# A change to a kernel

A Trainium2 kernel in Tile. Each change is traced through the code before it is run; then its result is given, and at the end why.

## The inputs

From the reference program:

~~~python
D_MODEL = 1024
BATCH = 1
SEQ = 512
DEPTH = 2
NUM_MIXERS = 4
RMS_EPS = 1e-6
ROPE_THETA = 500000.0
ATTN_BLOCK = 128
SSM_D_INNER = 2 * D_MODEL
SSM_HEAD_DIM = 64
SSM_N_HEADS = SSM_D_INNER // SSM_HEAD_DIM
SSM_D_STATE = 128
SSM_N_GROUPS = 8
SSM_CONV = 4
SSM_CHUNK = 128
SSM_BC_DIM = SSM_N_GROUPS * SSM_D_STATE
SSM_CONV_DIM = SSM_D_INNER + 2 * SSM_BC_DIM
SSM_IN_COLS = SSM_D_INNER + SSM_CONV_DIM + SSM_N_HEADS
SSM_DT_MIN = 0.001
SSM_DT_MAX = 0.1
MLA_N_HEADS = 16
MLA_Q_LORA = 3 * D_MODEL // 8
MLA_KV_LORA = D_MODEL // 4
MLA_NOPE_DIM = 128
MLA_ROPE_DIM = 64
MLA_V_DIM = 128
MLA_QK_DIM = MLA_NOPE_DIM + MLA_ROPE_DIM
MLA_WIDTH = MLA_N_HEADS * MLA_V_DIM
MLA_IN_COLS = MLA_Q_LORA + MLA_KV_LORA + MLA_ROPE_DIM + MLA_WIDTH
FOX_N_HEADS = 16
FOX_HEAD_DIM = 128
FOX_WIDTH = FOX_N_HEADS * FOX_HEAD_DIM
FOX_IN_COLS = 3 * FOX_WIDTH + FOX_N_HEADS + FOX_WIDTH
FOX_F_BIAS_MEAN = 3.0
DIL_CONFIGS = ((128, 1), (512, 4), (2048, 16))
DIL_N_HEADS = 8
~~~

The reference program's inputs, by name, type and shape:

~~~text
x: float32 [1, 512, 1024]
norm_w: float32 [2, 1024]
final_norm_w: float32 [1024]
ssm_in_w: float32 [1, 1024, 6176]
ssm_conv_w: float32 [1, 4, 4096]
ssm_conv_b: float32 [1, 4096]
ssm_dt_bias: float32 [1, 32]
ssm_A_log: float32 [1, 32]
ssm_D: float32 [1, 32]
ssm_norm_w: float32 [1, 2048]
ssm_out_w: float32 [1, 2048, 1024]
mla_in_w: float32 [1, 1024, 2752]
mla_q_norm_w: float32 [1, 384]
mla_kv_norm_w: float32 [1, 256]
mla_uq_w: float32 [1, 384, 3072]
mla_ukv_w: float32 [1, 256, 4096]
mla_out_w: float32 [1, 2048, 1024]
fox_in_w: float32 [0, 1024, 8208]
fox_f_bias: float32 [0, 16]
fox_out_w: float32 [0, 2048, 1024]
dil_in_w: float32 [0, 1024, 10240]
dil_out_w: float32 [0, 1024, 1024]
~~~

## The kernel

This version passes the check below. Parts that the changes do not touch are left out, as marked.

~~~python
# ... lines 1 to 3 stand in the diff
import concourse.bass as bass
import concourse.tile as tile
from concourse import mybir
F32 = mybir.dt.float32
F32R = mybir.dt.float32r
AF = mybir.ActivationFunctionType
ALU = mybir.AluOpType
P = 128
T = 512
D = 1024
KD = D // P
NCH = T // P
EPS = 1e-6
NG = 8
NH = 32
MH = 16
QL, KVL = 384, 256
SCALE = 192.0 ** -0.5
C_CW, C_CB, C_NW0, C_NW1, C_FW, C_SNW, C_D, C_QW, C_KW = 0, 128, 160, 168, 176, 184, 200, 216, 219
C_N = 221
K_ID, K_TRIU, K_SLOW, K_ONES, K_MASK, K_COS, K_SIN = 0, 128, 256, 384, 512, 1024, 1536
# ... lines 25 to 31 stand in the diff
        self.n = 0
    def nm(self, s):
        self.n += 1
        return f"{s}_{self.n}"
    def build(self):
        tc, nc, ctx = self.tc, self.nc, self.ctx
# ... lines 38 to 45 stand in the diff
        self.res = pool("res", 8)
        self.dram = pool("dram", 1, space=bass.MemoryType.DRAM)
        const = self.const
        self.xs = []
# ... lines 50 to 57 stand in the diff
        self.ones = self.con[:, K_ONES:K_ONES + P]
        self.phase, self.group, self.before, self.head = "", [], [], None
        self.wq = []
        self.wpos = self.wload = 0
        self.wraws = []
        self.wready = {}
# ... lines 64 to 71 stand in the diff
            self.wq.append(("w", U_M1 + i))
        self.wq += [("w", U_MZ + i) for i in range(4)] + [("ua", 0), ("ub", 0), ("uc", 0), ("w", U_MZ + 4)]
        out = [("w", U_OUT1 + i) for i in range(16)]
        for h in range(14):
            j = h // 2 + 1
# ... lines 77 to 82 stand in the diff
            self.ps, self.wk = ps, wk
            self.ssm()
        with tc.tile_pool(name="ps_m", bufs=1, space=bass.MemoryType.PSUM) as ps, \
                tc.tile_pool(name="mla", bufs=2) as wk:
# ... lines 87 to 93 left out
    def E(self, out, in_, func, **k):
        if self.phase != "E":
            pre = self.nc.scalar.preload_act_table_set("natural_log_exp_and_others")
            self.link(pre, self.group)
            self.phase, self.group, self.head = "E", [pre], pre
        i = self.nc.scalar.activation(out, in_, func, **k)
        self.link(i, [self.head])
        self.group.append(i)
        return i
    def S(self, out, in_, **k):
        if self.phase != "S":
            self.before = self.group
            self.phase, self.group = "S", []
        i = self.nc.scalar.activation(out, in_, AF.Silu, **k)
# ... lines 108 to 121 stand in the diff
        return self.wready.pop(key)
    def prefetch(self, want):
        while self.wload < min(want + 1, len(self.wq)):
            self.wraws.append(self.load_weight(*self.wq[self.wload]))
            self.wload += 1
        while self.wpos < min(want, len(self.wq)):
            self.wready[self.wq[self.wpos]] = self.split_weight(self.wraws.pop(0), 2 if self.wpos == 0 else 1)
            self.wpos += 1
    def load_weight(self, kind, idx):
        n = {"w": 1024, "ua": 1024, "ub": 640, "uc": 512}[kind]
        raw = self.wraw.tile([P, n], F32, tag="raw", name=self.nm("raw"))
        parts = 2 if self.wload == 0 else 1
        for i in range(parts):
            s = slice(i * n // parts, (i + 1) * n // parts)
            self.nc.sync.dma_start(raw[:, s], self.t[kind][idx, :, s])
        return raw
    def split_weight(self, raw, parts):
        nc = self.nc
        n = raw.shape[1]
        hi = self.whi.tile([P, n], F32R, tag="hi", name=self.nm("whi"))
        lo = self.wlo.tile([P, n], F32R, tag="lo", name=self.nm("wlo"))
        for i in range(parts):
            s = slice(i * n // parts, (i + 1) * n // parts)
            nc.scalar.copy(hi[:, s], raw[:, s])
            nc.vector.tensor_tensor(lo[:, s], raw[:, s], hi[:, s].bitcast(F32), op=ALU.subtract)
# ... lines 147 to 165 stand in the diff
    def split(self, src, tagp, pool, n=T, tag=None):
        nc = self.nc
        hi = pool.tile([P, n], F32R, tag=tagp + "h", name=self.nm(tagp + "h"))
        lo = pool.tile([P, n], F32R, tag=tagp + "l", name=self.nm(tagp + "l"))
        nc.scalar.copy(hi[:], src)
        nc.vector.tensor_tensor(lo[:], src, hi[:].bitcast(F32), op=ALU.subtract)
        return hi, lo
    def rstd_of(self, pssum, n):
# ... lines 174 to 177 left out
        self.E(r0[:], pssum, AF.Ln, scale=1.0 / n)
        self.E(r0[:], r0[:], AF.Exp, scale=-0.5)
# ... lines 180 to 191 left out
    def sumsq(self, tiles, n, pstag):
        nc = self.nc
        acc = None
        for x in tiles:
            sq = self.nrm.tile([P, T], F32, tag="sq", name=self.nm("sq"), bufs=1)
            nc.scalar.activation(sq[:], x, AF.Square)
            if acc is None:
                acc = self.nrm.tile([P, T], F32, tag="sqa", name=self.nm("sqa"))
# ... lines 200 to 202 left out
        hi = self.nrm.tile([P, T], F32R, tag="r0", name=self.nm("sqh"))
        lo = self.nrm.tile([P, T], F32R, tag="rt", name=self.nm("sql"))
        nc.scalar.copy(hi[:], acc[:])
        nc.vector.tensor_tensor(lo[:], acc[:], hi[:].bitcast(F32), op=ALU.subtract)
        ps = self.ps.tile([P, T], F32, tag=pstag, name=self.nm("pssq"), bufs=self.bufs[pstag])
# ... lines 208 to 210 left out
    def ssm(self):
        tc, nc, t, wk = self.tc, self.nc, self.t, self.wk
        self.epst = {}
        self.st = {}
        self.bufs = {"aux": 3, "yd": 1, "yo": 1, "mm": 3}
        aux = lambda: self.ps.tile([P, T], F32, tag="aux", name=self.nm("aux"), bufs=3)
        col = lambda i: self.cols[:, i:i + 1]
# ... lines 218 to 220 left out
            x = self.res.tile([P, T], F32, tag="res", name=self.nm("x"))
# ... lines 222 to 227 left out
        wdt = wk.tile([P, KD, NH], F32, name="wdt", bufs=1)
        nc.sync.dma_start(wdt[:], t["wdt"])
        nc.sync.dma_start(self.con[:], t["con"][:, :K_MASK])
        nc.sync.dma_start(self.rows[:], t["rows"])
        self.onesr = self.const.tile([P, P], F32R, name="onesr")
        nc.vector.tensor_copy(self.onesr[:], self.ones)
        vh, vl = [], []
        for k in range(KD):
            a = self.o16.tile([P, T], F32R, tag="o", name=self.nm("vh"))
            b = self.o16.tile([P, T], F32R, tag="o", name=self.nm("vl"))
            nc.scalar.activation(a[:], self.xs[k][:], AF.Copy, scale=col(C_NW0 + k))
            nc.vector.scalar_tensor_tensor(b[:], self.xs[k][:], col(C_NW0 + k), a[:].bitcast(F32), op0=ALU.mult,
                                           op1=ALU.subtract)
            vh.append(a)
            vl.append(b)
# ... lines 243 to 290 stand in the diff
        for k in range(8):
# ... lines 292 to 309 stand in the diff
        for i in (0, 2):
            nc.scalar.copy(w4[:, :, i, :], wdt[:])
            nc.vector.tensor_tensor(w4[:, :, i + 1, :], wdt[:], w4[:, :, i, :].bitcast(F32), op=ALU.subtract)
        ps = aux()
        for k in range(KD):
            lhs = w4[:, k].rearrange("p a b -> p (a b)")
            nc.tensor.matmul(ps[:], lhs, vh[k][:], start=k == 0, stop=False)
# ... lines 317 to 333 stand in the diff
        z3 = z[:].rearrange("p (c h) -> p c h", c=NCH)
        v.tensor_tensor(z3, d1[:, :, 0, :], d1[:, :, 1, :], op=ALU.add)
        v.tensor_tensor(z3, z3, self.rows[:, None, 0:NH].to_broadcast(sh), op=ALU.add)
        e = small("de")
# ... lines 338 to 341 left out
        self.E(e[:], e[:], AF.Exp, scale=-1.0)
        v.tensor_scalar(y[:], e[:], 2.0, None, op0=ALU.add)
        v.reciprocal(y[:], y[:])
        v.tensor_tensor(y[:], y[:], e[:], op=ALU.mult)
        v.tensor_tensor(e[:], y[:], y[:], op=ALU.mult)
        v.tensor_scalar(q[:], e[:], 2.0 / 15, 2.0 / 13, op0=ALU.mult, op1=ALU.add)
        for n in (11, 9, 7, 5, 3, 1):
            v.tensor_tensor(q[:], q[:], e[:], op=ALU.mult)
            v.tensor_scalar(q[:], q[:], 2.0 / n, None, op0=ALU.add)
        v.tensor_tensor(q[:], q[:], y[:], op=ALU.mult)
        v.scalar_tensor_tensor(dt[:], z[:], 0.0, q[:], op0=ALU.max, op1=ALU.add)
        self.dt = dt
        nea = small("nea", NH)
        self.E(nea[:], self.rows[:, NH:2 * NH], AF.Exp)
        a4 = wk.tile([P, NCH, 4, NH], F32, name="a4", tag="u", bufs=2)
        for i in range(4):
            v.scalar_tensor_tensor(a4[:, :, i, :], dt[:].rearrange("p (c h) -> p c h", c=NCH), -1.0,
# ... lines 359 to 366 stand in the diff
                             start=True, stop=True)
        acT = wk.tile([P, T], F32, name="acT", tag="u", bufs=2)
        eac = wk.tile([P, T], F32, name="eac", tag="u2", bufs=1)
        nc.vector.tensor_copy(acT[:], pa[:])
        self.E(eac[:], acT[:], AF.Exp)
        self.ac_d = self.dram.tile([NH, T], F32, name="ac_d")
# ... lines 373 to 380 stand in the diff
        self.ac = small("ac")
        v.tensor_copy(self.ac[:].rearrange("p (c h) -> p c h", c=NCH),
                      pq[:].rearrange("p (c a h) -> p c a h", c=NCH, a=4)[:, :, 0, :])
        pd = aux()
# ... lines 385 to 387 left out
        self.E(de[:], pd[:, :2 * P], AF.Exp)
        self.dend = de[:, :P]
        self.dtot = de[:, P:]
# ... lines 391 to 425 stand in the diff
            self.S(o[:], o[:])
    def lexp(self, g):
        nc, wk, v = self.nc, self.wk, self.nc.vector
        ac3 = self.ac[:].rearrange("p (c h) -> p c h", c=NCH)
        Ls = []
        for h in range(4):
            hh = 4 * g + h
            L = wk.tile([P, T], F32, tag="L", name=self.nm("L"), bufs=4)
            nc.sync.dma_start(L[:], self.ac_d[hh:hh + 1, :].to_broadcast([P, T]))
            for c in range(NCH):
                s = slice(c * P, (c + 1) * P)
                v.tensor_scalar(L[:, s], L[:, s], ac3[:, c, hh:hh + 1], 0.0, op0=ALU.subtract, op1=ALU.min)
# ... lines 438 to 526 stand in the diff
        for j, y in enumerate(ys):
            self.nc.vector.scalar_tensor_tensor(y[:], y[:], self.cols[:, C_SNW + 2 * g + j:C_SNW + 2 * g + j + 1], r[:],
                                                op0=ALU.mult, op1=ALU.mult)
        return ys
    def bank(self, name):
        return self.ps.tile([P, T], F32, tag="b", name=self.nm(name), bufs=8)
    def mla(self):
        tc, nc, t, wk = self.tc, self.nc, self.t, self.wk
        v = nc.vector
        self.bufs = {"b": 8}
        col = lambda i: self.cols[:, i:i + 1]
        con = wk.tile([P, K_N - K_MASK], F32, name="con2", bufs=1)
        nc.sync.dma_start(con[:], t["con"][:, K_MASK:])
        self.mask, self.cosT, self.sinT = con[:, 0:T], con[:, T:2 * T], con[:, 2 * T:3 * T]
        hd = self.dram.tile([NCH, P, D], F32, name="hd")
        vh, vl = [], []
        for k in range(KD):
            h = self.h[k]
            a = self.act.tile([P, T], F32R, tag="ah", name=self.nm("vh"))
# ... lines 546 to 552 left out
        for i in range(6):
# ... lines 554 to 559 left out
            if i >= 2:
                c = i - 2
                for n in range(2):
                    pt = self.bank("pt")
# ... lines 564 to 581 left out
        lo, hi = slice(0, 64), slice(64, 128)
        zt = []
        F = [{} for _ in range(8)]
        def zgemm(i):
            w = self.weight("w", U_MZ + i)
            ps = self.bank("mm")
            yield from self.gemm(ps[:], w, vh, vl, KD)
            z = self.o16.tile([P, T], F32, tag="o", name=self.nm("z"))
            v.tensor_tensor(z[:], ps[:], r1[:], op=ALU.mult)
            zt.append(z)
            yield 8 * 0.216
# ... lines 593 to 595 left out
        def front_a(j):
# ... lines 597 to 600 left out
            raw = wk.tile([P, T], F32, tag="rraw", name=self.nm("rraw"), bufs=1)
# ... lines 602 to 619 left out
        def front_b(j):
# ... lines 621 to 632 left out
            for half in range(2):
                ps = self.bank("mm")
                for c2 in range(2):
                    c = 2 * half + c2
                    s = slice(c * P, (c + 1) * P)
                    seq = []
                    for k in range(2):
                        wc = slice(k * 256, k * 256 + 256)
                        seq += [(kh[k][:, s], wh[:, wc]), (kh[k][:, s], wl[:, wc]), (kl[k][:, s], wh[:, wc])]
                    for i, (a, b) in enumerate(seq):
                        nc.tensor.matmul(ps[:, c2 * 256:(c2 + 1) * 256], a, b, start=i == 0, stop=i == 5)
                va = wk.tile([P, T], F32R, tag="va", name=self.nm("va"), bufs=3)
                vb = wk.tile([P, T], F32R, tag="vb", name=self.nm("vb"), bufs=3)
                nc.scalar.copy(va[:], ps[:])
                v.tensor_tensor(vb[:], ps[:], va[:].bitcast(F32), op=ALU.subtract)
# ... lines 648 to 707 stand in the diff
        self.hh = []
        hd2 = hd
        def out0():
            yield from self.out_tok(zt, 0, hd2)
        def norm(tiles, n, cw):
            pss = self.sumsq([x[:] for x in tiles], n, "b")
            r = self.rstd_of(pss, n)
            hs, ls = [], []
            for i, x in enumerate(tiles):
                v.scalar_tensor_tensor(x[:], x[:], col(cw + i), r[:], op0=ALU.mult, op1=ALU.mult)
                a = wk.tile([P, T], F32R, tag="ch", name=self.nm("ch"), bufs=5)
                b = wk.tile([P, T], F32R, tag="cl", name=self.nm("cl"), bufs=5)
                nc.scalar.copy(a[:], x[:])
                v.tensor_tensor(b[:], x[:], a[:].bitcast(F32), op=ALU.subtract)
# ... lines 722 to 724 left out
        outg = out0()
        self.run(zgemm(0))
        qh, ql = norm(cq[:3], QL, C_QW)
        self.run(zgemm(1))
        kh, kl = norm(cq[3:5], KVL, C_KW)
        self.run(zgemm(2))
        kr = rope(cq[5])
        k1 = wk.tile([P, T], F32R, name="k1", bufs=1)
        k2 = wk.tile([P, T], F32R, name="k2", bufs=1)
        lo, hi = slice(0, 64), slice(64, 128)
        nc.scalar.copy(k1[lo, :], kr[lo, :])
        nc.scalar.copy(k2[hi, :], kr[hi, :])
        v.tensor_tensor(k2[lo, :], kr[lo, :], k1[lo, :].bitcast(F32), op=ALU.subtract)
        v.tensor_tensor(k1[hi, :], kr[hi, :], k2[hi, :].bitcast(F32), op=ALU.subtract)
        self.run(zgemm(3))
# ... lines 740 to 746 stand in the diff
            feed, cost = [], 0.0
            j = h // 2 + 1
            if h < 14:
                feed.append(front_a(j) if h % 2 == 0 else front_b(j))
                cost += 5.2 if h % 2 == 0 else 5.9
# ... lines 752 to 762 stand in the diff
        hs, ls = [], []
        for k in range(8):
            a, b = self.split(o[8 * half + k][:], "a", self.act)
            hs.append(a)
# ... lines 767 to 773 stand in the diff
        else:
            self.fw = [wk.tile([P, T], F32, tag=g, name=self.nm("fw"), bufs=1) for g in ("rraw", "rsw")]
            for n in range(2):
                nc.sync.dma_start(self.fw[n][:], t["fw"][:, n * T:(n + 1) * T])
            ss = [wk.tile([P, 8], F32, name=f"ss{c}", bufs=1) for c in range(NCH)]
            e = wk.tile([P, 1], F32, name="epsd", bufs=1)
            v.memset(e[:], EPS)
        def step(ps, c, w, n, ks, start, stop):
            hi, lo = w
            s = slice(c * P, (c + 1) * P)
            seq = []
            for q, k in enumerate(ks):
                m = slice(q * T, (q + 1) * T)
                seq += [(hs[k][:, s], hi[:, m]), (ls[k][:, s], hi[:, m]), (hs[k][:, s], lo[:, m])]
            for i, (a, b) in enumerate(seq):
                nc.tensor.matmul(ps[:], a, b, start=start and i == 0, stop=stop and i == 5)
        def done(ps, c, n):
# ... lines 791 to 795 left out
            st = ss[c]
# ... lines 797 to 811 left out
        for n in range(2):
            ps = [self.bank("ot") for _ in range(NCH)]
            base = U_OUT1 + 8 * half + 4 * n
            last = half == 1 and n == 1
            for u in range(2 if last else 4):
                w = self.weight("w", base + u)
                for c in range(NCH):
                    step(ps[c], c, w, n, (2 * u, 2 * u + 1), u == 0, u == 3)
                    yield 1.3
                    if u == 3:
                        done(ps[c], c, n)
            if last:
                w2, w3 = self.weight("w", base + 2), self.weight("w", base + 3)
                for c in range(NCH):
                    step(ps[c], c, w2, n, (4, 5), False, False)
                    step(ps[c], c, w3, n, (6, 7), False, True)
# ... lines 828 to 834 stand in the diff
    con = np.zeros((P, K_N), np.float32)
    con[:, K_ID:K_ID + P] = np.eye(P)
    con[:, K_TRIU:K_TRIU + P] = i[:, None] <= i[None, :]
# ... lines 838 to 846 left out
def _layout(x, norm_w, final_norm_w, ssm_in_w, ssm_conv_w, ssm_conv_b, ssm_dt_bias, ssm_A_log, ssm_D,
# ... lines 848 to 865 left out
    flat = lambda v: v.reshape(8, P, -1)
# ... lines 867 to 874 left out
    cols = np.concatenate([cw, c(ssm_conv_b[0]), c(norm_w[0]), c(norm_w[1]), c(final_norm_w), c(ssm_norm_w[0]),
# ... lines 876 to 878 left out
    wdt = win[:, 6144:].reshape(KD, P, NH).transpose(1, 0, 2)
# ... lines 880 to 896 left out
~~~

## The check

Each version is built for the chip and then run in the instruction-level simulator with its race detector on. The run must end, and the outputs must be finite and agree with the reference within bounds. A version can fail by a data race, a semaphore race, a deadlock, NaN or inf, wrong values, a read of memory that it has not written, or a refusal by the build. The simulator fills memory that was never written with NaN and refuses most reads of bytes that still belong to an earlier tile. Tile gives a tile its slot at its first write; tiles of one tag take their slots in the order in which the code first writes them, while other ready work may be reordered; a deadlock over slots is found when the kernel is built. The race detector takes semaphore waits and drains, with what follows from them, as order. Queue order serves between TensorE's matmuls and transposes, except in the row-tile case below; on another engine it does not order a compute instruction's write after an earlier compute instruction's read, whatever the distance. It also counts as data races, when nothing orders them, two engines on one PSUM bank and 32-partition quadrant, reads included; two matmuls from different row tiles of one tiling mode into one bank and quadrant; and two Pool instructions in which different Q7 cores both read or both write the same 16 partitions, the cores being counted from each operand's start partition. A wait on an engine's compute instruction covers its earlier compute instructions. Most reads of SBUF or PSUM bytes last written under another tensor's name are refused, padding included.

## Change 1, to the kernel above

~~~diff
--- before.py
+++ after.py
@@ -1,3 +1,4 @@
+import functools
 import itertools
 from contextlib import ExitStack
 import numpy as np
@@ -25,7 +26,91 @@
 K_N = 2048
 U_IN, U_OUT0, U_M1, U_MZ, U_OUT1 = 0, 48, 64, 70, 86
 U_TOK = True
+SC = (0.0, 0.1, 0.25, 0.4)
+TU = (0.08, 0.2, 0.38, 0.55)
+PR = (0.3, 0.48, 0.65, 0.8)
 U_N = 102
+class SSD:
+    def __init__(self, net, g, L, ys):
+        self.net, self.nc, self.wk, self.g, self.L, self.ys = net, net.nc, net.wk, g, L, ys
+        self.st = net.st.pop(g)
+        tri = lambda ap: ap.rearrange("p (c h) -> p c h", c=NCH)
+        self.dt, self.dend, self.dtot = tri(net.dt[:]), tri(net.dend), tri(net.dtot)
+        self.xw = self.wk.tile([P, 3, 4, 64], F32, tag="xw", name=net.nm("xw"), bufs=1)
+        self.xdt = []
+    def cb(self):
+        nc, net, wk, v = self.nc, self.net, self.wk, self.nc.vector
+        B, C = self.st["B"], self.st["C"]
+        ch = lambda ap: ap.rearrange("p (c s) -> p c s", c=NCH)
+        pb = net.ssd_aux()
+        for c in range(3):
+            s = slice(c * P, (c + 1) * P)
+            nc.tensor.transpose(pb[:, s], B[:, s], net.ident)
+        self.BT = wk.tile([P, 3 * P], F32, tag="BT", name=net.nm("BT"), bufs=1)
+        nc.scalar.copy(self.BT[:], pb[:, :3 * P])
+        pc = net.ssd_aux()
+        for c in range(NCH):
+            s = slice(c * P, (c + 1) * P)
+            nc.tensor.matmul(pc[:, s], B[:, s], C[:, s], start=True, stop=True)
+        cb = wk.tile([P, T], F32, tag="cb", name=net.nm("cb"), bufs=2)
+        v.tensor_tensor(ch(cb[:]), ch(pc[:]), net.triu[:, None, :].to_broadcast([P, NCH, P]), op=ALU.mult)
+        for L in self.L:
+            v.tensor_tensor(L[:], L[:], cb[:], op=ALU.mult)
+    def x(self, j):
+        nc, net, wk, v = self.nc, self.net, self.wk, self.nc.vector
+        x = self.st[f"x{j}"]
+        px = net.ssd_aux()
+        for c in range(NCH):
+            s = slice(c * P, (c + 1) * P)
+            nc.tensor.transpose(px[:, s], x[:, s], net.ident)
+        h0 = 4 * self.g + 2 * j
+        xp = wk.tile([P, NCH, 2, 64], F32, tag="xdt", name=net.nm("xdt"), bufs=2)
+        v.tensor_tensor(xp[:], px[:].rearrange("p (c h d) -> p c h d", c=NCH, h=2),
+                        self.dt[:, :, h0:h0 + 2].unsqueeze(3).to_broadcast([P, NCH, 2, 64]), op=ALU.mult)
+        v.tensor_tensor(self.xw[:, :, 2 * j:2 * j + 2, :], xp[:, :3],
+                        self.dend[:, :3, h0:h0 + 2].unsqueeze(3).to_broadcast([P, 3, 2, 64]), op=ALU.mult)
+        self.xdt.append(xp)
+    def states(self):
+        nc, net, wk, v = self.nc, self.net, self.wk, self.nc.vector
+        ps = [net.ssd_aux(), net.ssd_aux()]
+        flat = lambda ap: ap.rearrange("p a b -> p (a b)")
+        self.S = []
+        for c in range(3):
+            pp = ps[c // 2][:, (c % 2) * 256:(c % 2) * 256 + 256]
+            nc.tensor.matmul(pp, self.BT[:, c * P:(c + 1) * P], flat(self.xw[:, c]), start=True, stop=True)
+            s = wk.tile([P, 4, 64], F32, tag=f"S{c}", name=net.nm("S"), bufs=1)
+            if c == 0:
+                nc.scalar.copy(flat(s[:]), pp)
+            else:
+                d = self.dtot[:, c, 4 * self.g:4 * self.g + 4].unsqueeze(2).to_broadcast([P, 4, 64])
+                v.tensor_tensor(s[:], self.S[-1][:], d, op=ALU.mult)
+                v.tensor_tensor(flat(s[:]), pp, flat(s[:]), op=ALU.add)
+            self.S.append(s)
+    def y(self, j):
+        nc, net, wk, v, g = self.nc, self.net, self.wk, self.nc.vector, self.g
+        C = self.st["C"]
+        yd = net.ps.tile([P, T], F32, tag="yd", name=net.nm("yd"), bufs=1)
+        yo = net.ps.tile([P, T], F32, tag="yo", name=net.nm("yo"), bufs=1)
+        E = wk.tile([P, T], F32, tag="E", name=net.nm("E"), bufs=2)
+        h0 = 4 * g + 2 * j
+        nc.sync.dma_start(E[:64, :], net.ea_d[h0:h0 + 1, :].to_broadcast([64, T]))
+        nc.sync.dma_start(E[64:, :], net.ea_d[h0 + 1:h0 + 2, :].to_broadcast([64, T]))
+        for c in range(1, NCH):
+            s = slice(c * P, (c + 1) * P)
+            nc.tensor.matmul(yo[:, s], self.S[c - 1][:, 2 * j:2 * j + 2, :].rearrange("p a b -> p (a b)"), C[:, s],
+                             start=True, stop=True)
+        for c in range(NCH):
+            s = slice(c * P, (c + 1) * P)
+            for h in range(2):
+                nc.tensor.matmul(yd[64 * h:64 * h + 64, s], self.xdt[j][:, c, h, :], self.L[2 * j + h][:, s],
+                                 start=True, stop=True)
+        y = net.o16.tile([P, T], F32, tag="o", name=net.nm("y"))
+        v.tensor_tensor(E[:, P:], yo[:, P:], E[:, P:], op=ALU.mult)
+        d = net.cols[:, C_D + 2 * g + j:C_D + 2 * g + j + 1]
+        v.scalar_tensor_tensor(y[:], self.st[f"x{j}"][:], d, yd[:], op0=ALU.mult, op1=ALU.add)
+        v.tensor_tensor(y[:, P:], y[:, P:], E[:, P:], op=ALU.add)
+        v.tensor_tensor(y[:], y[:], self.st[f"z{j}"][:], op=ALU.mult)
+        self.ys.append(y)
 class Net:
     def __init__(self, ctx, tc, t):
         self.ctx, self.tc, self.nc, self.t = ctx, tc, tc.nc, t
@@ -38,8 +123,8 @@
         pool = lambda name, bufs, **k: ctx.enter_context(tc.tile_pool(name=name, bufs=bufs, **k))
         self.const = pool("const", 1)
         self.wraw = pool("wraw", 2)
-        self.whi = pool("whi", 2)
-        self.wlo = pool("wlo", 2)
+        self.whi = pool("whi", 3)
+        self.wlo = pool("wlo", 3)
         self.act = pool("act", 8)
         self.o16 = pool("o16", 16)
         self.nrm = pool("nrm", 1)
@@ -50,8 +135,6 @@
         self.cols = const.tile([P, C_N], F32, name="cols")
         self.con = const.tile([P, K_MASK], F32, name="con")
         self.rows = const.tile([P, 2 * NH], F32, name="rows")
-        self.eps = const.tile([P, 1], F32, name="eps")
-        nc.vector.memset(self.eps[:], EPS * D / P)
         self.ident = self.con[:, K_ID:K_ID + P]
         self.triu = self.con[:, K_TRIU:K_TRIU + P]
         self.slow = self.con[:, K_SLOW:K_SLOW + P]
@@ -64,8 +147,6 @@
         for g in range(NG):
             for i in range(6):
                 self.wq.append(("w", U_IN + 6 * g + i))
-            if g == 0:
-                pass
         for i in range(16):
             self.wq.append(("w", U_OUT0 + i))
         for i in range(6):
@@ -77,6 +158,7 @@
             self.wq += [("ua", j)] if h % 2 == 0 else [("ub", j), ("uc", j)]
             if h < 11:
                 self.wq.append(("w", U_MZ + 5 + h))
+            self.wq += [out.pop(0) for _ in range({11: 1, 12: 1, 13: 2}.get(h, 0))]
         self.wq += out
         with tc.tile_pool(name="ps_s", bufs=1, space=bass.MemoryType.PSUM) as ps, \
                 tc.tile_pool(name="ssm", bufs=2) as wk:
@@ -108,14 +190,15 @@
         self.link(i, self.before)
         self.group.append(i)
         return i
-    def weave(self, *gens):
-        live = [[0.0, n, g, total] for n, (g, total) in enumerate(gens) if g is not None]
-        while live:
-            it = min(live)
-            try:
-                it[0] += next(it[2]) / it[3]
-            except StopIteration:
-                live.remove(it)
+    def sched(self, feed, pieces=()):
+        pieces = sorted(pieces, key=lambda p: p[0])
+        done = 0.0
+        for cost in feed:
+            done += cost
+            while pieces and pieces[0][0] <= done:
+                pieces.pop(0)[1]()
+        for _, fn in pieces:
+            fn()
     def weight(self, kind, idx):
         key = (kind, idx)
         self.prefetch(self.wq.index(key) + 1 + self.LOOK)
@@ -147,19 +230,26 @@
         return hi, lo
     def mm(self, n=T):
         return self.ps.tile([P, n], F32, tag="mm", name=self.nm("mm"), bufs=3)
-    def gemm(self, ps, w, xh, xl, ks, base=0, start=True, stop=True):
-        nc = self.nc
+    def passes(self, w, xh, xl, ks, base=0):
         hi, lo = w
         seq = []
         for k in range(ks):
             c = slice(base + k * P, base + (k + 1) * P)
-            seq.append((hi[:, c], xh[k][:]))
-            seq.append((hi[:, c], xl[k][:]))
-            seq.append((lo[:, c], xh[k][:]))
+            seq += [(hi[:, c], xh[k][:]), (hi[:, c], xl[k][:]), (lo[:, c], xh[k][:])]
+        return seq
+    def gemm(self, ps, w, xh, xl, ks, base=0):
+        seq = self.passes(w, xh, xl, ks, base)
         for i, (a, b) in enumerate(seq):
-            nc.tensor.matmul(ps, a, b, start=start and i == 0, stop=stop and i == len(seq) - 1)
-            if i % 8 == 7 and i < len(seq) - 1:
-                yield 8 * 0.216
+            self.nc.tensor.matmul(ps, a, b, start=i == 0, stop=i == len(seq) - 1)
+            if i % 6 == 5 and i < len(seq) - 1:
+                yield 6 * 0.216
+    def gemm2(self, ps, ws, xh, xl, ks):
+        seqs = [self.passes(w, xh, xl, ks) for w in ws]
+        for k in range(ks):
+            for p, seq in zip(ps, seqs):
+                for i in range(3 * k, 3 * k + 3):
+                    self.nc.tensor.matmul(p, seq[i][0], seq[i][1], start=i == 0, stop=i == 3 * ks - 1)
+            yield 6 * 0.216
     def run(self, g):
         for _ in g:
             pass
@@ -243,48 +333,48 @@
             if k == 0:
                 self.wready[self.wq[0]] = self.split_weight(raw0, 2)
                 self.wpos = 1
+        self.ssd_aux = aux
         box = []
         def norm0():
             pss = self.sumsq([x[:] for x in self.xs], D, "aux")
             box.append(self.rstd_of(pss, D))
-            yield 1
-        gen = self.ssm_in(0, None, None, (vh, vl, lambda: box[0], 6))
-        self.start0(gen, norm0(), self.ssm_dt(wdt, aux, vh, vl, lambda: box[0]))
+        dt = self.ssm_dt(wdt, aux, vh, vl, lambda: box[0])
+        step = lambda: next(dt, None)
+        self.sched(self.ssm_in(0, None, None, (vh, vl, lambda: box[0] if box else None, 6)),
+                   [(15.3, norm0), (15.4, step), (23.0, step), (30.0, step)])
+        step()
         r = box[0]
         uh, ul = [], []
         def scaled():
-            for k in range(KD):
-                u = wk.tile([P, T], F32, tag="u", name=self.nm("u"), bufs=2)
-                nc.vector.scalar_tensor_tensor(u[:], self.xs[k][:], col(C_NW0 + k), r[:], op0=ALU.mult, op1=ALU.mult)
-                a, b = self.split(u[:], "a", self.act)
-                uh.append(a)
-                ul.append(b)
-                yield 1
+            k = len(uh)
+            u = wk.tile([P, T], F32, tag="u", name=self.nm("u"), bufs=2)
+            nc.vector.scalar_tensor_tensor(u[:], self.xs[k][:], col(C_NW0 + k), r[:], op0=ALU.mult, op1=ALU.mult)
+            a, b = self.split(u[:], "a", self.act)
+            uh.append(a)
+            ul.append(b)
         gn = []
         self.silus(0)
         for g in range(NG):
-            Ls = self.lexp(g)
             ys = []
+            q = SSD(self, g, self.lexp(g), ys)
+            if g == 0:
+                pieces = [(1.2 + 1.5 * k, scaled) for k in range(KD)]
+                pieces += [(6.5, q.cb), (9, lambda: q.x(0)), (10.5, lambda: q.x(1)), (15.5, q.states),
+                           (20, lambda: q.y(0)), (26, lambda: q.y(1))]
+            else:
+                pieces = [(1, q.cb), (2.4, lambda: q.x(0)), (3.8, lambda: q.x(1)), (9, q.states),
+                          (14, lambda: q.y(0)), (19, lambda: q.y(1))]
             if g + 1 < NG:
-                pre = (scaled(), 16.0) if g == 0 else (None, 1)
                 mid = (vh, vl, lambda: r, 3) if g == 0 else (uh, ul, None, 0)
-                self.weave((self.ssd(g, Ls, aux, ys), 6.0), pre, (self.ssm_in(g + 1, uh, ul, mid), 31.1))
+                self.sched(self.ssm_in(g + 1, uh, ul, mid), pieces)
                 self.silus(g + 1)
+                gn += self.gnorm(g, ys)
             else:
                 self.part = []
-                self.weave((self.ssd(g, Ls, aux, ys), 6.0),
-                           (self.out_half(gn, 0, U_OUT0, [t["x"][k] for k in range(KD)]), 41.5))
-            gn += self.gnorm(g, ys)
+                pieces.append((31, lambda: gn.extend(self.gnorm(g, ys))))
+                self.sched(self.out_half(gn, 0, U_OUT0, [t["x"][k] for k in range(KD)]), pieces)
         self.run(self.out_half(gn, 1, U_OUT0, None))
         self.h = self.part
-    def start0(self, gen, norm, dt):
-        for n in range(3):
-            next(gen)
-        self.run(norm)
-        for n, g in enumerate(gen):
-            if n >= 4:
-                next(dt, None)
-        self.run(dt)
     def out_half(self, o, half, base, resid):
         nc = self.nc
         hs, ls = [], []
@@ -292,18 +382,24 @@
             a, b = self.split(o[8 * half + k][:], "a", self.act)
             hs.append(a)
             ls.append(b)
-            yield 0.01
-        for m in range(KD):
+        def add(m, ps):
+            if half == 0:
+                r = self.res.tile([P, T], F32, tag="res", name=self.nm("res"))
+                nc.sync.dma_start(r[:], resid[m])
+                self.part.append(r)
+            r = self.part[m]
+            nc.vector.tensor_tensor(r[:], ps[:], r[:], op=ALU.add)
+        for m in range(KD - 2):
             w = self.weight("w", base + 8 * half + m)
             ps = self.mm()
             yield from self.gemm(ps[:], w, hs, ls, 8)
-            if half == 0:
-                r = self.res.tile([P, T], F32, tag="res", name=self.nm("res"))
-                nc.scalar.dma_start(r[:], resid[m])
-                self.part.append(r)
-            r = self.part[m]
-            nc.vector.tensor_tensor(r[:], ps[:], r[:], op=ALU.add)
-            yield 8 * 0.216
+            add(m, ps)
+            yield 6 * 0.216
+        ws = [self.weight("w", base + 8 * half + m) for m in (KD - 2, KD - 1)]
+        ps = [self.mm(), self.mm()]
+        yield from self.gemm2([p[:] for p in ps], ws, hs, ls, 8)
+        for i in range(2):
+            add(KD - 2 + i, ps[i])
     def ssm_dt(self, wdt, aux, vh, vl, r):
         nc, wk, t = self.nc, self.wk, self.t
         w4 = wk.tile([P, KD, 4, NH], F32R, name="w4", bufs=1)
@@ -317,17 +413,13 @@
             nc.tensor.matmul(ps[:], lhs, vl[k][:], start=False, stop=k == KD - 1)
         small = lambda name, n=P, bufs=1: wk.tile([P, n], F32, name=name, tag=name, bufs=bufs)
         d0 = wk.tile([P, T], F32, name="d0", tag="u", bufs=2)
-        yield 1
         nc.vector.tensor_tensor(d0[:], ps[:], r()[:], op=ALU.mult)
-        yield 1
-        yield 1
+        yield
         pt = aux()
         for c in range(NCH):
             nc.tensor.transpose(pt[:, c * P:(c + 1) * P], d0[:, c * P:(c + 1) * P], self.ident)
         d1 = wk.tile([P, NCH, 4, NH], F32, name="d1", tag="u", bufs=2)
         nc.scalar.copy(d1[:].rearrange("p c a h -> p (c a h)"), pt[:])
-        yield 1
-        yield 1
         v = nc.vector
         sh = [P, NCH, NH]
         z = small("dz")
@@ -359,8 +451,7 @@
                                    nea[:, None, :].to_broadcast(sh), op0=ALU.mult, op1=ALU.mult)
         a = small("da")
         v.tensor_copy(a[:].rearrange("p (c h) -> p c h", c=NCH), a4[:, :, 0, :])
-        for _ in range(6):
-            yield 1
+        yield
         pa = aux()
         for c in range(NCH):
             nc.tensor.matmul(pa[:, c * P:(c + 1) * P], a4[:, c].rearrange("p a h -> p (a h)"), self.triu,
@@ -373,8 +464,7 @@
         self.ea_d = self.dram.tile([NH, T], F32, name="ea_d")
         nc.sync.dma_start(self.ac_d[:], acT[:NH, :])
         nc.sync.dma_start(self.ea_d[:], eac[:NH, :])
-        for _ in range(2):
-            yield 1
+        yield
         pq = aux()
         for c in range(NCH):
             nc.tensor.transpose(pq[:, c * P:(c + 1) * P], acT[:, c * P:(c + 1) * P], self.ident)
@@ -391,35 +481,48 @@
     def ssm_in(self, g, uh, ul, early):
         nc, wk = self.nc, self.wk
         col = lambda i: self.cols[:, i:i + 1]
-        out = {}
+        out, wait = {}, []
         for i, (name, ct) in enumerate((("B", 16 + g), ("C", 24 + g), ("x0", 2 * g), ("x1", 2 * g + 1),
                                         ("z0", 0), ("z1", 0))):
-            w = self.weight("w", U_IN + 6 * g + i)
+            w = self.weight("w", U_IN + 6 * g + i) if g < NG - 1 or i < 5 else None
             xh, xl, r = early[:3] if i < early[3] else (uh, ul, None)
             if g == 0 and i in (3, 4):
                 tag = "yd" if i == 3 else "yo"
                 ps = self.ps.tile([P, T], F32, tag=tag, name=self.nm(tag), bufs=1)
+            elif w is not None:
+                ps = self.mm()
+            if g == NG - 1 and i >= 4:
+                if i == 4:
+                    zps = [ps, self.mm()]
+                    ws = [w, self.weight("w", U_IN + 6 * g + 5)]
+                    yield from self.gemm2([p[:] for p in zps], ws, xh, xl, KD)
+                ps = zps[i - 4]
             else:
-                ps = self.mm()
-            yield from self.gemm(ps[:], w, xh, xl, KD)
-            if r is not None:
-                yield 0.01
-            o = wk.tile([P, T], F32, tag=name, name=self.nm(name), bufs=2)
-            src = ps
-            if r is not None:
-                src = o if i >= 4 else wk.tile([P, T], F32, tag="u", name=self.nm("raw"), bufs=2)
-                nc.vector.tensor_tensor(src[:], ps[:], r()[:], op=ALU.mult)
-            if i < 4:
-                nc.scalar.activation(o[:], src[:], AF.Identity, bias=col(C_CB + ct), scale=col(C_CW + 4 * ct + 3))
-                for d in (1, 2, 3):
-                    nc.vector.scalar_tensor_tensor(o[:, d:], src[:, :T - d], col(C_CW + 4 * ct + 3 - d),
-                                                   o[:, d:], op0=ALU.mult, op1=ALU.add)
-            elif r is None:
-                nc.scalar.copy(o[:], ps[:])
-            out[name] = o
-            if i == 5:
-                self.st[g] = out
-            yield 8 * 0.216
+                yield from self.gemm(ps[:], w, xh, xl, KD)
+            wait.append(functools.partial(self.ssm_evac, g, i, name, ct, ps, r, out))
+            if r is None or r() is not None:
+                while wait:
+                    wait.pop(0)()
+            yield 6 * 0.216
+        while wait:
+            wait.pop(0)()
+        self.st[g] = out
+    def ssm_evac(self, g, i, name, ct, ps, r, out):
+        nc, wk = self.nc, self.wk
+        col = lambda i: self.cols[:, i:i + 1]
+        o = wk.tile([P, T], F32, tag=name, name=self.nm(name), bufs=2)
+        out[name] = o
+        src = ps
+        if r is not None:
+            src = o if i >= 4 else wk.tile([P, T], F32, tag="u", name=self.nm("raw"), bufs=2)
+            nc.vector.tensor_tensor(src[:], ps[:], r()[:], op=ALU.mult)
+        if i < 4:
+            nc.scalar.activation(o[:], src[:], AF.Identity, bias=col(C_CB + ct), scale=col(C_CW + 4 * ct + 3))
+            for d in (1, 2, 3):
+                nc.vector.scalar_tensor_tensor(o[:, d:], src[:, :T - d], col(C_CW + 4 * ct + 3 - d),
+                                               o[:, d:], op0=ALU.mult, op1=ALU.add)
+        elif r is None:
+            nc.scalar.copy(o[:], ps[:])
     def silus(self, g):
         for n in ("B", "C", "x0", "x1", "z0", "z1"):
             o = self.st[g][n]
@@ -438,89 +541,6 @@
             self.E(L[:], L[:], AF.Exp)
             Ls.append(L)
         return Ls
-    def ssd(self, g, Ls4, aux, ys):
-        nc, wk, t = self.nc, self.wk, self.t
-        v = nc.vector
-        col = lambda i: self.cols[:, i:i + 1]
-        st = self.st.pop(g)
-        B, C = st["B"], st["C"]
-        ch = lambda ap: ap.rearrange("p (c s) -> p c s", c=NCH)
-        dt3 = self.dt[:].rearrange("p (c h) -> p c h", c=NCH)
-        de3 = self.dend.rearrange("p (c h) -> p c h", c=NCH)
-        to3 = self.dtot.rearrange("p (c h) -> p c h", c=NCH)
-        ac3 = self.ac[:].rearrange("p (c h) -> p c h", c=NCH)
-        pc = aux()
-        for c in range(NCH):
-            s = slice(c * P, (c + 1) * P)
-            nc.tensor.matmul(pc[:, s], B[:, s], C[:, s], start=True, stop=True)
-        cb = wk.tile([P, T], F32, tag="cb", name=self.nm("cb"), bufs=2)
-        v.tensor_tensor(ch(cb[:]), ch(pc[:]), self.triu[:, None, :].to_broadcast([P, NCH, P]), op=ALU.mult)
-        pb = aux()
-        for c in range(3):
-            s = slice(c * P, (c + 1) * P)
-            nc.tensor.transpose(pb[:, s], B[:, s], self.ident)
-        BT = wk.tile([P, 3 * P], F32, tag="BT", name=self.nm("BT"), bufs=1)
-        nc.scalar.copy(BT[:], pb[:, :3 * P])
-        yield 1.2
-        xw = wk.tile([P, 3, 4, 64], F32, tag="xw", name=self.nm("xw"), bufs=1)
-        xps = []
-        for j in range(2):
-            x = st[f"x{j}"]
-            px = aux()
-            for c in range(NCH):
-                s = slice(c * P, (c + 1) * P)
-                nc.tensor.transpose(px[:, s], x[:, s], self.ident)
-            h0 = 4 * g + 2 * j
-            xp = wk.tile([P, NCH, 2, 64], F32, tag="xdt", name=self.nm("xdt"), bufs=2)
-            v.tensor_tensor(xp[:], px[:].rearrange("p (c h d) -> p c h d", c=NCH, h=2),
-                            dt3[:, :, h0:h0 + 2].unsqueeze(3).to_broadcast([P, NCH, 2, 64]), op=ALU.mult)
-            v.tensor_tensor(xw[:, :, 2 * j:2 * j + 2, :], xp[:, :3],
-                            de3[:, :3, h0:h0 + 2].unsqueeze(3).to_broadcast([P, 3, 2, 64]), op=ALU.mult)
-            xps.append(xp)
-            yield 0.43
-        pst = aux()
-        pst2 = aux()
-        S = []
-        for c in range(3):
-            pp = pst[:, c * 256:(c + 1) * 256] if c < 2 else pst2[:, :256]
-            nc.tensor.matmul(pp, BT[:, c * P:(c + 1) * P], xw[:, c].rearrange("p a b -> p (a b)"),
-                             start=True, stop=True)
-            s = wk.tile([P, 4, 64], F32, tag=f"S{c}", name=self.nm("S"), bufs=1)
-            if c == 0:
-                nc.scalar.copy(s[:].rearrange("p a b -> p (a b)"), pp)
-            else:
-                v.tensor_tensor(s[:], S[-1][:], to3[:, c, 4 * g:4 * g + 4].unsqueeze(2).to_broadcast([P, 4, 64]),
-                                op=ALU.mult)
-                v.tensor_tensor(s[:].rearrange("p a b -> p (a b)"), pp, s[:].rearrange("p a b -> p (a b)"), op=ALU.add)
-            S.append(s)
-        yield 1.3
-        for j in range(2):
-            yd = self.ps.tile([P, T], F32, tag="yd", name=self.nm("yd"), bufs=1)
-            yo = self.ps.tile([P, T], F32, tag="yo", name=self.nm("yo"), bufs=1)
-            E = wk.tile([P, T], F32, tag="E", name=self.nm("E"), bufs=2)
-            h0 = 4 * g + 2 * j
-            nc.sync.dma_start(E[:64, :], self.ea_d[h0:h0 + 1, :].to_broadcast([64, T]))
-            nc.sync.dma_start(E[64:, :], self.ea_d[h0 + 1:h0 + 2, :].to_broadcast([64, T]))
-            Ls = Ls4[2 * j:2 * j + 2]
-            for L in Ls:
-                v.tensor_tensor(L[:], L[:], cb[:], op=ALU.mult)
-            for c in range(1, NCH):
-                s = slice(c * P, (c + 1) * P)
-                nc.tensor.matmul(yo[:, s], S[c - 1][:, 2 * j:2 * j + 2, :].rearrange("p a b -> p (a b)"), C[:, s],
-                                 start=True, stop=True)
-            for c in range(NCH):
-                s = slice(c * P, (c + 1) * P)
-                for h in range(2):
-                    nc.tensor.matmul(yd[64 * h:64 * h + 64, s], xps[j][:, c, h, :], Ls[h][:, s], start=True, stop=True)
-            yield 1.5
-            x = st[f"x{j}"]
-            y = self.o16.tile([P, T], F32, tag="o", name=self.nm("y"))
-            v.tensor_tensor(E[:, P:], yo[:, P:], E[:, P:], op=ALU.mult)
-            v.scalar_tensor_tensor(y[:], x[:], col(C_D + 2 * g + j), yd[:], op0=ALU.mult, op1=ALU.add)
-            v.tensor_tensor(y[:, P:], y[:, P:], E[:, P:], op=ALU.add)
-            v.tensor_tensor(y[:], y[:], st[f"z{j}"][:], op=ALU.mult)
-            ys.append(y)
-            yield 0.01
     def gnorm(self, g, ys):
         pss = self.sumsq([y[:] for y in ys], 256, "aux")
         r = self.rstd_of(pss, 256)
@@ -648,60 +668,50 @@
                 f["v"].append((va, vb))
                 yield 1.3
         probs = [[] for _ in range(MH)]
-        def scores(h):
-            f, i, pr = F[h // 2], h % 2, probs[h]
+        def score(h, b):
+            f, i = F[h // 2], h % 2
             (qa, qb_), (ka, kb_) = f["q", i], f["k", i]
             r = f["r", i]
-            for b in range(NCH):
-                n = P * (b + 1)
-                s = slice(b * P, (b + 1) * P)
-                ps = self.bank("s")
-                seq = [(qa[:, s], ka[:, :n]), (qa[:, s], kb_[:, :n]), (qb_[:, s], ka[:, :n]),
-                       (r[:, s], k1[:, :n]), (r[:, s], k2[:, :n])]
-                for k, (x, y) in enumerate(seq):
-                    nc.tensor.matmul(ps[:, :n], x, y, start=k == 0, stop=k == 4)
-                p = wk.tile([P, n], F32, tag=f"p{b}", name=self.nm("p"), bufs=2)
-                st = wk.tile([P, 4], F32, tag="st", name=self.nm("st"), bufs=8)
-                v.tensor_tensor_reduce(p[:], ps[:, :n], self.mask[:, T - n:], -SCALE, 3.0e38, ALU.add, ALU.min,
-                                       st[:, 0:1])
-                self.E(p[:], p[:], AF.Exp, scale=-1.0, bias=st[:, 0:1], accum_out=st[:, 1:2])
-                v.reciprocal(st[:, 2:3], st[:, 1:2])
-                v.tensor_scalar(p[:], p[:], st[:, 2:3], None, op0=ALU.mult)
-                pr.append(p)
-                yield 5 * max(0.107, n * 0.216 / 512)
-        def context(h):
-            f, i, pr = F[h // 2], h % 2, probs[h]
-            po = self.bank("po")
-            vc = slice(i * P, (i + 1) * P)
-            parts = []
-            def transpose(kb):
-                n = T - kb * P
-                pt = self.bank("pt")
-                for b in range(kb, NCH):
-                    nc.tensor.transpose(pt[:, (b - kb) * P:(b - kb + 1) * P], pr[b][:, kb * P:(kb + 1) * P], self.ident)
-                ph = wk.tile([P, T], F32R, tag="ph", name=self.nm("ph"))
-                pl = wk.tile([P, T], F32R, tag="pl", name=self.nm("pl"))
-                nc.scalar.copy(ph[:, :n], pt[:, :n])
-                v.tensor_tensor(pl[:, :n], pt[:, :n], ph[:, :n].bitcast(F32), op=ALU.subtract)
-                parts.append((ph, pl))
-            def product(kb):
-                n = T - kb * P
-                ph, pl = parts[kb]
-                va, vb = f["v"][kb // 2]
-                s = slice((kb % 2) * 256 + i * P, (kb % 2) * 256 + (i + 1) * P)
-                seq = [(va[:, s], ph[:, :n]), (vb[:, s], ph[:, :n]), (va[:, s], pl[:, :n])]
-                for k, (x, y) in enumerate(seq):
-                    nc.tensor.matmul(po[:, kb * P:], x, y, start=kb == 0 and k == 0, stop=kb == NCH - 1 and k == 2)
-            transpose(0)
-            yield 0.43
-            for kb in range(NCH):
-                if kb + 1 < NCH:
-                    transpose(kb + 1)
-                    yield (3 - kb) * 0.107
-                product(kb)
-                yield 3 * 0.216 * (4 - kb) / 4
-            o = zt[h]
-            v.tensor_tensor(o[:], po[:], o[:], op=ALU.mult)
+            n = P * (b + 1)
+            s = slice(b * P, (b + 1) * P)
+            ps = self.bank("s")
+            seq = [(qa[:, s], ka[:, :n]), (qa[:, s], kb_[:, :n]), (qb_[:, s], ka[:, :n]),
+                   (r[:, s], k1[:, :n]), (r[:, s], k2[:, :n])]
+            for k, (x, y) in enumerate(seq):
+                nc.tensor.matmul(ps[:, :n], x, y, start=k == 0, stop=k == 4)
+            p = self.res.tile([P, n], F32, tag="res", name=self.nm("p"))
+            st = wk.tile([P, 4], F32, tag="st", name=self.nm("st"), bufs=8)
+            v.tensor_tensor_reduce(p[:], ps[:, :n], self.mask[:, T - n:], -SCALE, 3.0e38, ALU.add, ALU.min,
+                                   st[:, 0:1])
+            self.E(p[:], p[:], AF.Exp, scale=-1.0, bias=st[:, 0:1], accum_out=st[:, 1:2])
+            v.reciprocal(st[:, 2:3], st[:, 1:2])
+            v.tensor_scalar(p[:], p[:], st[:, 2:3], None, op0=ALU.mult)
+            probs[h].append(p)
+        parts, acc = [[] for _ in range(MH)], {}
+        def turn(h, kb):
+            n = T - kb * P
+            pt = self.bank("pt")
+            for b in range(kb, NCH):
+                nc.tensor.transpose(pt[:, (b - kb) * P:(b - kb + 1) * P], probs[h][b][:, kb * P:(kb + 1) * P],
+                                    self.ident)
+            ph = wk.tile([P, T], F32R, tag="ph", name=self.nm("ph"))
+            pl = wk.tile([P, T], F32R, tag="pl", name=self.nm("pl"))
+            nc.scalar.copy(ph[:, :n], pt[:, :n])
+            v.tensor_tensor(pl[:, :n], pt[:, :n], ph[:, :n].bitcast(F32), op=ALU.subtract)
+            parts[h].append((ph, pl))
+        def product(h, kb):
+            f, i, n = F[h // 2], h % 2, T - kb * P
+            if kb == 0:
+                acc[h] = self.bank("po")
+            po = acc[h]
+            ph, pl = parts[h][kb]
+            va, vb = f["v"][kb // 2]
+            s = slice((kb % 2) * 256 + i * P, (kb % 2) * 256 + (i + 1) * P)
+            seq = [(va[:, s], ph[:, :n]), (vb[:, s], ph[:, :n]), (va[:, s], pl[:, :n])]
+            for k, (x, y) in enumerate(seq):
+                nc.tensor.matmul(po[:, kb * P:], x, y, start=kb == 0 and k == 0, stop=kb == NCH - 1 and k == 2)
+            if kb == NCH - 1:
+                v.tensor_tensor(zt[h][:], po[:], zt[h][:], op=ALU.mult)
         def chain(*gs):
             for g in gs:
                 yield from g
@@ -740,7 +750,7 @@
         zsilu(0)
         self.run(front_a(0))
         self.run(front_b(0))
-        self.weave((scores(0), 2.97), (zgemm(4), 4.0))
+        self.sched(zgemm(4), [(0.1 + b, functools.partial(score, 0, b)) for b in range(NCH)])
         for h in range(MH):
             if h and h % 4 == 0:
                 zsilu(h // 4)
@@ -752,11 +762,16 @@
             if h < 11:
                 feed.append(zgemm(5 + h))
                 cost += 5.2
-            if h >= 14:
-                feed.append(itertools.islice(outg, 14) if h == 14 else outg)
-                cost += 20.0
-            self.weave((context(h), 2.85), (scores(h + 1), 2.97) if h + 1 < MH else (None, 1),
-                       (chain(*feed), cost))
+            if h >= 11:
+                k = (4, 4, 5, 9, 10)[h - 11]
+                feed.append(itertools.islice(outg, k))
+                cost += 1.3 * k
+            at = SC if h + 1 < MH else ()
+            pieces = [(x * cost, functools.partial(score, h + 1, b)) for b, x in enumerate(at)]
+            pieces += [(x * cost, functools.partial(turn, h, b)) for b, x in enumerate(TU)]
+            pieces += [(x * cost, functools.partial(product, h, b)) for b, x in enumerate(PR)]
+            self.sched(chain(*feed), pieces)
+        self.run(outg)
         self.run(self.out_tok(zt, 1, None))
     def out_tok(self, o, half, hd):
         nc, wk, v, t = self.nc, self.wk, self.nc.vector, self.t
@@ -767,7 +782,7 @@
             ls.append(b)
         if half == 0:
             for c in range(NCH):
-                r = [self.res.tile([P, T], F32, tag="res", name=self.nm("hr")) for _ in range(2)]
+                r = [self.o16.tile([P, T], F32, tag="o", name=self.nm("hr")) for _ in range(2)]
                 for n in range(2):
                     nc.sync.dma_start(r[n][:], hd[c, :, n * T:(n + 1) * T])
                 self.hh.append(r)
@@ -828,7 +843,7 @@
                     done(ps[c], c, n)
                     yield 2.6
 def hybrid_ssd_mla_kernel(tc, t):
-    with ExitStack() as ctx:
+    with ExitStack() as ctx, tc.manual_schedule(engines={mybir.EngineType.PE}):
         Net(ctx, tc, t).build()
 def _constants():
     i = np.arange(P)
~~~

### Trace

1. Hunks in order.
 - Imports gain `functools`. Constants SC, TU and PR appear. Class `SSD` replaces `ssd` (PSUM tags aux, yd, yo; SBUF tags xw, BT, cb, S0-2, xdt, E, o).
 - `whi` and `wlo` go from 2 to 3 buffers, and `eps` is removed.
 - `wq` interleaves four `out` keys at h = 11, 12, 13.
 - `weave` becomes `sched`. `gemm` loses start/stop and yields every 6 matmuls. `passes` and `gemm2` are new.
 - `ssm` loses `start0`. `out_half` does its last two columns in pairs. `ssm_dt` has three yields. `ssm_in` defers its evacuations to `ssm_evac`.
 - `context` and `scores` become `score`, `turn`, `product`. The p tiles move to tag "res" and the hr tiles to tag "o".
 - The whole build runs under `manual_schedule` for PE.

2. Prologue. Do the deferred evacuations see `box[0]`, and do the PSUM slots suffice? One gemm has 24 matmuls and four yields of 1.296, so 5.18. Tiles i = 0, 1, 2 fill the three "mm" banks and finish at 15.55. `(15.3, norm0)` and `(15.4, step)` both run there, in that order, so `box` is filled before `d0` calls `r()`. Tile 3 goes to yd; then `while wait: wait.pop(0)()` evacuates 0 to 3. Tile 4 goes to yo. Tile 5 needs an "mm" bank, freed by evacuation 0, which depends on the pssq matmul, earlier in PE order. There is no cycle.

3. Tag "u" has two buffers. First writes run d0, raw0 to raw3, d1, a4, acT. The transposes of d0 run at 23.3, before the second half of gemm 4 finishes. Suppose raw1 were to wait for d0: that release is a transpose issued before gemm 5 and needing only d0 and an aux bank. The raws are then freed by ScalarE and VectorE alone. `ssm_dt` has three yields, hence four segments: 15.4, 23, 30 and the trailing `step()`. Every segment runs, so `ac`, `dend`, `dtot`, `ac_d` and `ea_d` are written before `lexp(0)` and `SSD`.

4. Group 0. Are `uh`, `ul` full when tile 3 of `ssm_in(1)` builds `passes`? The last `scaled` is due at 11.7 and runs at 12.96; tile 3 starts after 15.55. All 8 entries exist. `y(0)` at 20 takes an "o" slot; all 16 held vh/vl, whose last readers are tiles 0 to 2 of `ssm_in(1)`, issued by 15.55.

5. `SSD` against the old `ssd`. `cb` writes BT from `pb[:, :3 * P]`, all transposed first, and multiplies all four L by cb before `y`. In `states`, c = 0, 1, 2 land at ps[0] 0, ps[0] 256, ps[1] 0, each 256 columns, as before. Each is a closed start/stop group, so a second start in that bank clears only bits, as the Trainium skill's PSUM page states, and nothing accumulates later. xw is filled in both halves by x(0) and x(1) before `states`. `yo` columns P onward are written and only those are read. `st.pop(g)` follows `self.st[g] = out`. VectorE reads at most one PSUM input in each new instruction.

6. Last group. In `ssm_in(7)`, i = 4 takes ps, a second mm and both weights; i = 5 has `w = None` and takes `zps[1]`. So no weight is popped twice. `gemm2` keeps its two accumulations in two banks, with start at pass 0 and stop at pass 23 of each. Two weights held plus one looked ahead fill three slots. LOOK is in a line left out; a larger value would only leave a later split waiting for matmuls that do not need it. In `out_half(0)`, gn entries 0 to 7 are groups 0 to 3. `gnorm(7)` at 31 appends before half 1 needs entries 14 and 15.

7. SBUF space. whi and wlo grow by 8192 bytes together. In the MLA phase tags p0 to p3 vanish: 2 × (512 + 1024 + 1536 + 2048) = 10240 bytes, so that phase shrinks. The SSM phase comes to roughly 191 KiB with the printed tags, against about 208 KiB usable. There is room.

8. Tag "res" in MLA: 8 slots, four p tiles per head. `score(h+1)` needs the slots of head h-1, whose four `turn` calls were flushed when the previous `sched` ended. `turn(h, kb)` reads blocks b ≥ kb at columns up to (b+1)·P, which `score` wrote. Head inputs: the old `weave` ran the first block of `scores(h+1)` before any feed step, so its operands existed before that iteration; the new one runs after at least one step.

9. ph/pl have two buffers. Sorted fractions give turn0 .08, turn1 .2, product0 .3, turn2 .38, product1 .48, turn3 .55, product2 .65, product3 .8. Turn2 takes the slot that product0 freed, turn3 that of product1. Under fixed PE order no product waits for a later turn. va has three slots and two per pair: the second new va waits for product(h, 1), near 5.3 of 11.1, and one bank stays full meanwhile.

10. `outg`. Half 0 yields 2 × 4 × 4 = 32 times, and 4+4+5+9+10 = 32. h = 11 uses out0 after ub6, uc6; h = 12 out1 after ua7; h = 13 out2 and one step of out3 after ub7, uc7; h = 14 finishes out3, then out4 and part of out5. This matches `wq`. The trailing `done` runs in `self.run(outg)`. Four "ot" banks plus po leave three for s, pt and front tiles. The new four wait only on `done` of the old four, issued earlier.

11. Tag "o" at h = 11. All 16 slots hold z tiles, since zgemm(15) ran at h = 10. `out_tok` first splits o[0] to o[7], already multiplied by products of heads 0 to 7, and zsilu(0), (1) are past. The eight hr tiles then take those eight slots, while heads 8 to 15 keep theirs. The split itself takes act slots of vh/vl, last read by zgemm(15), earlier on PE. The DMA reads hd, which earlier writes filled.

12. Removed names. `eps`, `weave`, `start0` and gemm's start/stop have no printed use left: the Ln in `rstd_of` passes no bias. Lines 174-177, 180-191 and the fronts are left out, so any hidden use cannot be judged.

13. Weighing. The riskiest new access is the hr DMA into an "o" slot; it is closed by the splits of o[0] to o[7] that precede it in `out_tok`. The fixed PE order is the other risk, and each slot wait followed leads to an earlier PE instruction or to one that needs no blocked bank. The forecast is that the version passes, with residual doubt over unseen lines.

Verdict before the run: it passes the check (chance of passing: 77 in 100).

### Result

The version passed the check.

## Why change 1 passed

A near version deadlocked:

~~~text
DeadlockException: Deadlock detected!
Tile ah_1603_7597 (needed by I-7599, InstTensorCopy from kernel.py::259) is waiting for a slot of tag 'ah' of pool 'act' (bufs=8); all of that tag's slots are held by ah_1424_6827, ah_1426_6831, ah_1428_6835, ah_1430_6839, ah_1432_6843, ah_1434_6847, ah_1436_6851, ah_1438_6855.
Tile raw_1455_6885 (needed by I-6886, InstDMACopy from kernel.py::218) is waiting for a slot of tag 'raw' of pool 'wraw' (bufs=2); all of that tag's slots are held by raw_1453_6881, raw_1454_6883.
[cut]
~~~

From that version to this one:

~~~diff
--- before.py
+++ after.py
@@ -159,4 +159,5 @@
             if h < 11:
                 self.wq.append(("w", U_MZ + 5 + h))
+            self.wq += [out.pop(0) for _ in range({11: 1, 12: 1, 13: 2}.get(h, 0))]
         self.wq += out
         with tc.tile_pool(name="ps_s", bufs=1, space=bass.MemoryType.PSUM) as ps, \
~~~

The weight queue could most easily have broken it. `prefetch` loads and splits keys strictly in `wq` order, into `whi` and `wlo` of three slots, while `manual_schedule` fixes the PE order. At h = 11 `outg` asks for `U_OUT1`, its first key, after `front_b(6)`. The line `self.wq += [out.pop(0) for _ in range({11: 1, 12: 1, 13: 2}.get(h, 0))]` puts that key directly after `ub`, `uc` of pair 6. The queue then follows the order of use: four output keys at h = 11, 12, 13, 13.

The near version lacks only that line, so `ua`, `ub`, `uc` of pair 7 stand ahead of the first output key. They fill three slots. They are read by `front_a(7)` and `front_b(7)`, which PE issues after the output matmuls that wait for a fourth.

The message fits. `raw_1455` finds both raw slots held, likely because their splits wait for `hi` and `lo`. `ah_1603`, likely a split of `out_tok` half 1, waits on eight `ah` tiles, likely half 0's, whose matmuls are stuck. The cut part would have to show `hi`. The rule, slots in first-write order against a fixed PE order, comes from the code and the check's text.

On a chip. No chip run of this version is shown, and a pass in the simulator leaves that open.

The trace in hindsight. The forecast was right. Step 10 decided it: it matched the yields, 4+4+5+9+10 = 32, with the queue at h = 11, 12 and 13, and the recount agrees. It did not say what a mismatch costs: three unread weights in three slots ahead of the one PE needs. Step 13 ranked the hr DMA first and the PE order second; the near run shows the queue line was the fragile one. No step's conclusion is false, but step 2 gives `gemm` four yields: it has three, and the fourth is `ssm_in`'s own, so 5.18 per tile stands. Step 6 rested on the left-out `LOOK`; step 7's 191 KiB cannot be formed in full from the printed lines; step 12 left hidden uses open. The pass settles the space total and the removed names for the build and the simulator.

To carry over. When matmul order is fixed and weights are prefetched through a queue into a few slots, list the queue beside the order of use for each interleaved head. Count how many unread weights stand ahead of each requested key against the slots.
